# A change to a kernel

A Trainium2 kernel in Tile. Each change is traced through the code before it is run; then its result is given, and at the end why.

## The inputs

From the reference program:

~~~python
D_MODEL = 1024
BATCH = 1
SEQ = 512
DEPTH = 2
EXPAND = 2
MIX_WIDTH = EXPAND * D_MODEL
HG_WIDTH = MIX_WIDTH // 2
HG_HEAD_DIM = 128
HG_HEADS = HG_WIDTH // HG_HEAD_DIM
HG_CHUNK = 64
ATT_WIDTH = MIX_WIDTH - HG_WIDTH
ATT_HEAD_DIM = 64
ATT_HEADS = ATT_WIDTH // ATT_HEAD_DIM
ATT_KV_HEADS = max(1, ATT_HEADS // 8)
ATT_GROUP = ATT_HEADS // ATT_KV_HEADS
KV_WIDTH = ATT_KV_HEADS * ATT_HEAD_DIM
WINDOW = 128
ATT_BLOCK = 128
ATT_SCALE = 1.0 / math.sqrt(ATT_HEAD_DIM)
ROPE_THETA = 10000.0
NORM_EPS = 1e-6
NEG_INF = -1e30
LB_FLOOR = 1e-20
SPLIT_SIZES = (HG_WIDTH, HG_WIDTH, HG_WIDTH, HG_WIDTH, ATT_WIDTH, KV_WIDTH, KV_WIDTH, ATT_WIDTH)
IN_WIDTH = int(sum(SPLIT_SIZES))
SPLIT_POINTS = tuple(int(v) for v in np.cumsum(SPLIT_SIZES)[:-1])
kernel_name = "hymba_hgrn2_swa_sink_hybrid"
_drawn_inputs = setup_inputs
def setup_inputs(seed: int = 0) -> dict:
    key = jax.random.key(seed)
    ks = jax.random.split(key, 9)
    x = jax.random.normal(ks[0], (BATCH, SEQ, D_MODEL), dtype=jnp.float32)
    w_in = jax.random.normal(ks[1], (DEPTH, D_MODEL, IN_WIDTH), dtype=jnp.float32) * D_MODEL ** -0.5
    w_out = jax.random.normal(ks[2], (DEPTH, MIX_WIDTH, D_MODEL), dtype=jnp.float32) * MIX_WIDTH ** -0.5
    g_pre = 1.0 + 0.05 * jax.random.normal(ks[3], (DEPTH, D_MODEL), dtype=jnp.float32)
    g_post = 1.0 + 0.05 * jax.random.normal(ks[4], (DEPTH, D_MODEL), dtype=jnp.float32)
    lb_param = 0.1 * jax.random.normal(ks[5], (DEPTH, HG_WIDTH), dtype=jnp.float32)
    g_head = 1.0 + 0.05 * jax.random.normal(ks[6], (DEPTH, HG_HEAD_DIM), dtype=jnp.float32)
    sinks = jax.random.normal(ks[7], (DEPTH, ATT_HEADS), dtype=jnp.float32)
    return {"x": x, "w_in": w_in, "w_out": w_out, "g_pre": g_pre, "g_post": g_post,
            "lb_param": lb_param, "g_head": g_head, "sinks": sinks}
def setup_inputs(seed=0):
    import zlib
    import numpy as np
    out = dict(_drawn_inputs(seed))
    spreads = {}
    factors = {'lb_param': 7.75, 'sinks': 4.523}
    for name, (base, spread) in spreads.items():
        noise = np.random.default_rng([zlib.crc32(name.encode()), seed]).standard_normal(out[name].shape)
        drawn = base * np.exp(spread * noise) if base else spread * noise
        out[name] = jnp.asarray(drawn.astype(out[name].dtype))
    for name, factor in factors.items():
        out[name] = (out[name] * factor).astype(out[name].dtype)
    return out
~~~

## The kernel

This version passes the check below.

~~~python
from collections import deque
from contextlib import ExitStack
import numpy as np
import concourse.bass as bass
import concourse.tile as tile
from concourse import mybir
from concourse._compat import with_exitstack
F32 = mybir.dt.float32
F32R = mybir.dt.float32r
U8 = mybir.dt.uint8
AF = mybir.ActivationFunctionType
ALU = mybir.AluOpType
AX = mybir.AxisListType
D_MODEL = 1024
SEQ = 512
DEPTH = 2
NT = SEQ // 128
KT = D_MODEL // 128
HEADS = 8
ATT_HEADS = 16
SCALE = 1.0 / np.sqrt(64.0)
EPS = 1e-6
NEG = -1e30
FLOOR = 1e-20
NSLAB = 12
QA, IV, FQ, ZA, ZH = 0, 2, 4, 8, 10
W_BUFS = 9
RAW_BUFS = 3
HG_N = 28
VLAG = 4
DEFER = 18
PJ, SC = 3, 3
LEAD = 4
POOL_SLABS = (QA,)
FB = 8
QB = 4
TB = {"s": 3, "a": 2, "b": 2, "u": 1, "z0": 2, "z1": 1}
def merge(*streams):
    live = [[g, 0.0, float(total)] for g, total in streams]
    while live:
        s = min(live, key=lambda e: e[1] / e[2])
        try:
            s[1] += next(s[0]) or 1.0
        except StopIteration:
            live.remove(s)
def chain(*gens):
    for g in gens:
        yield from g
def pair(a, b):
    gens = [a, b]
    while gens:
        for g in list(gens):
            try:
                yield next(g)
            except StopIteration:
                gens.remove(g)
def drain(g):
    for _ in g:
        pass
@with_exitstack
def hybrid_kernel(ctx: ExitStack, tc: tile.TileContext, x, wkv, win, wout, g_pre, g_post, lbp, ghead, sinks,
                  ident_c, cos_f, sin_f, cos_t, sin_t, masks_c, out):
    nc = tc.nc
    P = 128
    const = ctx.enter_context(tc.tile_pool(name="const", bufs=1))
    wp = ctx.enter_context(tc.tile_pool(name="wp", bufs=W_BUFS))
    hp = ctx.enter_context(tc.tile_pool(name="hp", bufs=1))
    big = ctx.enter_context(tc.tile_pool(name="big", bufs=1))
    tp = ctx.enter_context(tc.tile_pool(name="tp", bufs=2))
    sm = ctx.enter_context(tc.tile_pool(name="sm", bufs=4))
    ps = ctx.enter_context(tc.tile_pool(name="ps", bufs=2, space=bass.MemoryType.PSUM))
    dr = ctx.enter_context(tc.tile_pool(name="dr", bufs=1, space=bass.MemoryType.DRAM))
    def pin(ins):
        return tc.keep_in_program_order(ins)
    def pj():
        return ps.tile([P, 512], F32, tag="pj", name="pj", bufs=PJ)
    def sc():
        return ps.tile([P, 512], F32, tag="sc", name="sc", bufs=SC)
    def ac():
        return ps.tile([P, 512], F32, tag="ac", name="ac", bufs=8 - PJ - SC)
    def tmp(tag, dt=F32, n=1):
        t = tp.tile([P, n, 512] if n > 1 else [P, 512], dt, tag=tag, name=tag, bufs=TB[tag])
        return t
    def const_tile(src, shape, dt, name):
        t = const.tile(shape, dt, name=name)
        nc.sync.dma_start(t, src)
        return t
    x_mid = dr.tile([SEQ, D_MODEL], F32, name="x_mid")
    pieces = []
    slab_first = {}
    def plan(key, srcs):
        slab_first[key] = (len(pieces), len(srcs))
        pieces.extend(srcs)
    def plan_in(l, s):
        plan(("in", l, s), [win[l, s, k * P:(k + 1) * P, :] for k in range(KT)])
    def plan_out(l, part):
        base = {"h0": 0, "h1": 4, "a0": 8, "a1": 12}[part]
        plan(("out", l, part), [wout[l, ch, (base + k) * P:(base + k + 1) * P, :] for ch in range(2) for k in range(4)])
    ORDER = ["kv", QA, QA + 1, IV, IV + 1, FQ, ZA, FQ + 1, "a0", FQ + 2, ZA + 1, FQ + 3, "a1", ZH, "h0", ZH + 1, "h1"]
    plan_order = [(l, s) for l in range(DEPTH) for s in ORDER]
    for l in range(1, DEPTH):
        i = plan_order.index((l, "kv"))
        plan_order.insert(i - 1, plan_order.pop(i))
    for l, s in plan_order:
        if s == "kv":
            plan(("kv", l), [wkv[l, 2 * k * P:2 * (k + 1) * P, :].rearrange("(a p) c -> p a c", a=2) for k in range(KT // 2)])
        elif isinstance(s, int):
            plan_in(l, s)
        else:
            plan_out(l, s)
    on_pool = set()
    for key, (first, n) in slab_first.items():
        if key[0] == "kv" or key[2] in POOL_SLABS:
            on_pool.update(range(first, first + n))
    kv_pieces = {slab_first["kv", l][0] + j: l for l in range(DEPTH) for j in range(KT // 2)}
    kv_room = {0}
    ahead = {("kv", l): sum(slab_first["out", l - 1, "h1"]) for l in range(1, DEPTH)}
    for l in range(DEPTH - 1):
        ahead["out", l, "h1"] = sum(slab_first["out", l, "h1"]) - KT - LEAD
    raws = {}
    conv = {}
    state = {"raw": 0, "conv": 0}
    def w_load(n):
        while state["raw"] < min(n, len(pieces)):
            i = state["raw"]
            src = pieces[i]
            t = wp.tile([P, 512], F32, tag="raw", name="raw", bufs=RAW_BUFS)
            nc.sync.dma_start(t.rearrange("p (a c) -> p a c", a=2) if len(src.shape) == 3 else t, src)
            raws[i] = t
            state["raw"] += 1
    def w_conv(n):
        w_load(n)
        while state["conv"] < min(n, len(pieces)):
            i = state["conv"]
            if i in kv_pieces and kv_pieces[i] not in kv_room:
                return
            w_load(i + RAW_BUFS)
            v = raws.pop(i)
            if i in kv_pieces:
                hi, lo = (big.tile([P, 512], F32R, tag="v", name="wkv", bufs=8) for _ in range(2))
            else:
                hi = wp.tile([P, 512], F32R, tag="whi", name="whi")
                lo = wp.tile([P, 512], F32R, tag="wlo", name="wlo")
            nc.scalar.copy(hi, v)
            (nc.gpsimd if i in on_pool and i % 2 else nc.vector).tensor_tensor(lo, v, hi.bitcast(F32), op=ALU.subtract)
            conv[i] = (hi, lo)
            state["conv"] += 1
    def mm3(o, sta, mov, start, stop):
        nc.tensor.matmul(o, lhsT=sta[1], rhs=mov[0], start=start, stop=False)
        nc.tensor.matmul(o, lhsT=sta[0], rhs=mov[1], start=False, stop=False)
        nc.tensor.matmul(o, lhsT=sta[0], rhs=mov[0], start=False, stop=stop)
    waiting = []
    emitted = set()
    def later(steps, key, fn):
        waiting.append([steps, key, fn])
    def run_first():
        _, key, fn = waiting.pop(0)
        fn()
        emitted.add(key)
    def ensure(key):
        while key not in emitted:
            run_first()
    class Unit:
        def __init__(self, key, ks, sta, mov, evac, needs, ncol):
            self.key, self.ks, self.sta, self.mov, self.evac, self.needs, self.ncol = key, list(ks), sta, mov, evac, needs, ncol
            self.i = 0
    units, active, turn, slab_steps, slab_done = deque(), [], [0], {}, {}
    def enqueue(key, specs, ncol=512):
        for ks, sta, mov, evac, needs in specs:
            units.append(Unit(key, ks, sta, mov, evac, needs, ncol))
            slab_steps[key] = slab_steps.get(key, 0) + len(units[-1].ks)
            slab_done.setdefault(key, 0)
    def step():
        if not active or (len(active) == 1 and units and 2 * (len(active[0].ks) - active[0].i) <= len(active[0].ks)):
            u = units.popleft()
            first, n = slab_first[u.key]
            w_conv(first + n)
            u.w = [conv[first + j] for j in range(n)]
            for key in u.needs:
                ensure(key)
            u.o = pj()[:, 0:u.ncol]
            active.append(u)
        u = active[turn[0] % len(active)]
        turn[0] += 1
        k = u.ks[u.i]
        mm3(u.o, u.sta(k, u.w), u.mov(k, u.w), u.i == 0, u.i == len(u.ks) - 1)
        u.i += 1
        for e in waiting:
            e[0] -= 1
        while waiting and waiting[0][0] <= 0:
            run_first()
        slab_done[u.key] += 1
        first, n = slab_first[u.key]
        w_conv(ahead.get(u.key, first + n) + slab_done[u.key] * KT // slab_steps[u.key] + LEAD)
        if u.i == len(u.ks):
            active.remove(u)
            u.evac(u.o)
    def remaining(key):
        return sum(len(u.ks) - u.i for u in list(active) + list(units) if slab_first[u.key][0] <= slab_first[key][0])
    def through(key):
        while slab_done[key] < slab_steps[key]:
            step()
            yield 1.0
    def until(cond):
        while not cond():
            step()
    def proj_tok(key, ops, ncol, evac, need):
        if ncol == 512:
            mov = lambda k, w: w[k]
        else:
            mov = lambda k, w: tuple(t[:, (k % 2) * ncol:(k % 2 + 1) * ncol] for t in w[k // 2])
        enqueue(key, [(range(KT), lambda k, w, tt=tt: ops(k, tt), mov, lambda o, tt=tt: evac(tt, o), [need + (tt,)])
                      for tt in range(NT)], ncol)
    def proj_feat(key, l, evac):
        enqueue(key, [(range(KT), lambda k, w, m=m: (w[k][0][:, m * P:(m + 1) * P], w[k][1][:, m * P:(m + 1) * P]),
                       lambda k, w: (hT[l][0][:, k, :], hT[l][1][:, k, :]), lambda o, m=m: evac(m, o),
                       [("h", l, tt) for tt in range(NT)]) for m in range(4)])
    hT = {}
    def split_psum(hi, lo, src):
        nc.scalar.copy(hi, src)
        nc.vector.tensor_tensor(lo, src, hi.bitcast(F32), op=ALU.subtract)
    def rstd_of(ss, n, width, tagname):
        t = sm.tile([P, n], F32, tag=tagname, name=tagname)
        nc.gpsimd.tensor_scalar(t, ss, 1.0 / width, EPS, op0=ALU.mult, op1=ALU.add)
        r = sm.tile([P, n], F32, tag=tagname + "r", name=tagname + "r")
        nc.gpsimd.tensor_tensor(r, t, mhalf[:, 0:n], op=ALU.pow)
        return r
    def rstd2(ss):
        t = sm.tile([P, 1], F32, tag="s1", name="s1")
        nc.vector.scalar_tensor_tensor(t, ss[:, 0:1], EPS, ss[:, 1:2], op0=ALU.add, op1=ALU.add)
        r = sm.tile([P, 1], F32, tag="r1", name="r1")
        nc.gpsimd.tensor_tensor(r, t, mhalf[:, 0:1], op=ALU.pow)
        return r
    def halves(tag):
        t = tmp(tag, n=2)
        return [t[:, 0], t[:, 1]]
    def load_g(g):
        t = halves("b")
        for c in range(2):
            nc.sync.dma_start(t[c], g[c * 512:(c + 1) * 512].partition_broadcast(P))
        return t
    def pre_norm(tt, xt, g, hT, key, defer=0):
        ss = sm.tile([P, 2], F32, tag="ss", name="ss")
        xn2 = big.tile([P, 2, 512], F32, tag="q", name="xn", bufs=QB)
        for c in range(2):
            junk = tmp("u")
            nc.scalar.activation(junk, xt[c], AF.Square, scale=1.0 / 32.0, accum_out=ss[:, c:c + 1])
        r = rstd2(ss)
        for c in range(2):
            xn = xn2[:, c]
            nc.vector.scalar_tensor_tensor(xn, xt[c], r, g[c], op0=ALU.mult, op1=ALU.mult)
            def rest(c=c, xn=xn):
                o = sc()
                for j in range(4):
                    pin(nc.tensor.transpose(o[:, j * P:(j + 1) * P], xn[:, j * P:(j + 1) * P], ident))
                ov = o.rearrange("p (k t) -> p k t", k=4)
                sl = (slice(None), slice(4 * c, 4 * c + 4), slice(tt * P, (tt + 1) * P))
                split_psum(hT[0][sl], hT[1][sl], ov)
            later(defer, key if c == 1 else None, rest)
            if not defer:
                run_first()
    def new_hT():
        return (hp.tile([P, KT, SEQ], F32R, tag="hhi", name="hhi"), hp.tile([P, KT, SEQ], F32R, tag="hlo", name="hlo"))
    def layer(l, last):
        hops = lambda k, tt: tuple(t[:, k, tt * P:(tt + 1) * P] for t in hT[l])
        kst, vst, rot, oa = [], [], [], []
        def kv_evac(tt, o):
            if tt == 0:
                for _ in range(2):
                    kst.append([big.tile([P, 512], F32R, tag="fk", name="kst", bufs=FB) for _ in range(2)])
                    vst.append(big.tile([P, NT, P], F32R, tag="fk", name="vst", bufs=FB))
                rot.append(big.tile([P, 2, 512], F32, tag="q", name="cs", bufs=QB))
                nc.sync.dma_start(rot[0][:, 0], cos_f)
                nc.sync.dma_start(rot[0][:, 1], sin_f)
            rk = tmp("s")
            raw = rk[:, 0:256]
            nc.scalar.copy(raw, o)
            k4 = raw[:, 0:128].rearrange("p (v d) -> p v d", v=2)
            x1, x2 = k4[:, :, 0:32], k4[:, :, 32:64]
            cb = kcos[:, tt, :].unsqueeze(1).broadcast_to([P, 2, 32])
            sb = ksin[:, tt, :].unsqueeze(1).broadcast_to([P, 2, 32])
            kk = rk[:, 256:512].rearrange("p (v d) -> p v d", v=2)
            m = sm.tile([P, 4, 2, 32], F32, tag="km", name="km", bufs=1)
            nc.vector.tensor_tensor(m[:, 0], x1, cb, op=ALU.mult)
            nc.vector.tensor_tensor(m[:, 1], x2, sb, op=ALU.mult)
            nc.vector.tensor_tensor(m[:, 2], x2, cb, op=ALU.mult)
            nc.vector.tensor_tensor(m[:, 3], x1, sb, op=ALU.mult)
            nc.vector.tensor_tensor(kk[:, :, 0:32], m[:, 0], m[:, 1], op=ALU.subtract)
            nc.vector.tensor_tensor(kk[:, :, 32:64], m[:, 2], m[:, 3], op=ALU.add)
            nc.scalar.copy(kk[:, :, 64:128], kk[:, :, 0:64])
            def rest():
                kt = sc()
                ts_ = slice(tt * P, (tt + 1) * P)
                for v in range(2):
                    pin(nc.tensor.transpose(kt[:, v * P:(v + 1) * P], kk[:, v, :], ident))
                for v in range(2):
                    split_psum(kst[v][0][:, ts_], kst[v][1][:, ts_], kt[:, v * P:(v + 1) * P])
            later(16, ("k", l, tt), rest)
            for v in range(2):
                vr = raw[:, 128 + 64 * v:192 + 64 * v]
                nc.scalar.copy(vst[v][:, tt, 0:64], vr)
                nc.vector.tensor_tensor(vst[v][:, tt, 64:128], vr, vst[v][:, tt, 0:64].bitcast(F32), op=ALU.subtract)
        qs = {}
        def qa_stream(s):
            hold = {}
            def evac(m, o):
                cosf, sinf = rot[0][:, 0], rot[0][:, 1]
                if m % 2 == 0:
                    hold["a"] = a = big.tile([P, 2, 512], F32, tag="oy", name="rot", bufs=6)
                    nc.vector.tensor_tensor(a[:, 0], o, cosf, op=ALU.mult)
                    nc.vector.tensor_tensor(a[:, 1], o, sinf, op=ALU.mult)
                    return
                g = 2 * s + m // 2
                a = hold["a"]
                b = big.tile([P, 2, 512], F32, tag="oy", name="rot", bufs=6)
                nc.vector.tensor_tensor(b[:, 0], o, sinf, op=ALU.mult)
                nc.vector.tensor_tensor(b[:, 1], o, cosf, op=ALU.mult)
                stack = dr.tile([2, 2, P, 512], F32, tag="stack", name="stack", bufs=4)
                nc.gpsimd.tensor_tensor(a[:, 0], a[:, 0], b[:, 0], op=ALU.subtract)
                nc.gpsimd.tensor_tensor(b[:, 1], b[:, 1], a[:, 1], op=ALU.add)
                for r, h in ((a[:, 0], b[:, 0]), (b[:, 1], a[:, 1])):
                    nc.scalar.copy(h.bitcast(F32R), r)
                    nc.vector.tensor_tensor(r.bitcast(F32R), r, h, op=ALU.subtract)
                for j, t in ((0, a), (1, b)):
                    nc.sync.dma_start(stack[j].rearrange("i p t -> p i t"), t)
                st = big.tile([P, 4, 512], F32R, tag="b8", name="qs", bufs=2)
                for row, j, i in ((0, 1, 0), (32, 0, 1), (64, 0, 0), (96, 1, 1)):
                    nc.sync.dma_start(st[row:row + 32].bitcast(F32), stack[j, i].rearrange("(h p) t -> p h t", h=4))
                qs[g] = st
            proj_feat(("in", l, QA + s), l, evac)
        am4 = amask.unsqueeze(1).broadcast_to([P, 4, P])
        am2 = amask.unsqueeze(1).broadcast_to([P, 2, P])
        def att_scores(g, n):
            v = g // 2
            q = qs[g]
            hs = slice(4 * g, 4 * g + 4)
            t_ = slice(n * P, (n + 1) * P)
            mx_ = sm.tile([P, 4], F32, tag="mx", name="mx")
            cur = []
            if n == 0:
                S = sc()
                for h in range(4):
                    for p in range(2):
                        pin(nc.tensor.matmul(S[:, h * P:(h + 1) * P], lhsT=q[:, h, t_], rhs=kst[v][p][:, 0:P],
                                         start=(h == 0 and p == 0), stop=(h == 3 and p == 1)))
                Sv = S.rearrange("p (h s) -> p h s", h=4)
                nc.vector.copy_predicated(Sv, am4, neg.unsqueeze(2).broadcast_to([P, 4, P]))
                nc.vector.tensor_reduce(mx_, Sv, axis=AX.X, op=ALU.max)
                cur = [Sv[:, h, :] for h in range(4)]
            else:
                for hp_ in range(2):
                    S = sc()
                    for h in range(2):
                        for p in range(2):
                            pin(nc.tensor.matmul(S[:, h * 256:(h + 1) * 256], lhsT=q[:, 2 * hp_ + h, t_],
                                             rhs=kst[v][p][:, (n - 1) * P:(n + 1) * P],
                                             start=(h == 0 and p == 0), stop=(h == 1 and p == 1)))
                    Sv = S.rearrange("p (h s) -> p h s", h=2)
                    nc.vector.copy_predicated(Sv[:, :, P:2 * P], am2, Sv[:, :, 0:P])
                    nc.vector.tensor_reduce(mx_[:, 2 * hp_:2 * hp_ + 2], Sv[:, :, P:2 * P], axis=AX.X, op=ALU.max)
                    cur += [Sv[:, h, P:2 * P] for h in range(2)]
            negm = sm.tile([P, 4], F32, tag="negm", name="negm")
            nc.vector.scalar_tensor_tensor(negm, mx_, -SCALE, nsnk[:, l, hs], op0=ALU.mult, op1=ALU.min)
            ds_ = sm.tile([P, 4], F32, tag="ds", name="ds")
            nc.vector.tensor_tensor(ds_, snk[:, l, hs], negm, op=ALU.add)
            pt = tmp("s")
            sums = sm.tile([P, 4], F32, tag="sums", name="sums")
            for h in range(4):
                nc.scalar.activation(pt[:, h * P:(h + 1) * P], cur[h], AF.Exp, bias=negm[:, h:h + 1], scale=SCALE,
                                     accum_out=sums[:, h:h + 1])
            es = sm.tile([P, 4], F32, tag="es", name="es")
            nc.scalar.activation(es, ds_, AF.Exp)
            nc.vector.tensor_tensor(sums, sums, es, op=ALU.add)
            nc.vector.reciprocal(sums, sums)
            pv = pt.rearrange("p (h s) -> p h s", h=4)
            nc.gpsimd.tensor_tensor(pv, pv, sums.unsqueeze(2).broadcast_to([P, 4, P]), op=ALU.mult)
            return pt
        def att_transpose(g, n, pt, odd):
            T = sc()
            for h in range(4):
                pin(nc.tensor.transpose(T[:, h * P:(h + 1) * P], pt[:, h * P:(h + 1) * P], ident))
            tt_ = tmp("a", F32R, 2)
            split_psum(tt_[:, 0], tt_[:, 1], T)
            if n == 0:
                return [(n, tt_[:, 0]), (n, tt_[:, 1])]
            terms = []
            for which in range(2):
                if which == 0:
                    d = big.tile([P, 2, 512], F32R, tag="oy", name="pcur", bufs=6) if odd else tmp("b", F32R, 2)
                else:
                    d = big.tile([P, 2, 512], F32R, tag="q", name="pprev", bufs=QB)
                sg = -1 if which == 0 else 1
                nc.gpsimd.affine_select(out=d.rearrange("p a (h t) -> p (a h) t", h=4),
                                        in_=tt_.bitcast(F32).rearrange("p a (h t) -> p (a h) t", h=4),
                                        pattern=[[0, 8], [-sg, P]], compare_op=ALU.is_ge, fill=0.0,
                                        base=-which, channel_multiplier=sg)
                terms += [(n - which, d[:, 0]), (n - which, d[:, 1])]
            return terms
        def att_value(g, n, terms):
            v = g // 2
            t_ = slice(n * P, (n + 1) * P)
            if g == len(oa):
                oa.append(big.tile([P, 2, 512], F32, tag="oy", name="oa", bufs=6))
            U = ac()
            for i, (blk, d) in enumerate(terms):
                pin(nc.tensor.matmul(U, lhsT=vst[v][:, blk, :], rhs=d, start=(i == 0), stop=(i == len(terms) - 1)))
            ul = tmp("u")
            nc.scalar.copy(ul[0:64, :], U[64:128, :])
            Uv = U.rearrange("p (a b t) -> p a b t", a=2, b=2)
            lv = ul.rearrange("p (a b t) -> p a b t", a=2, b=2)
            for b in range(2):
                nc.vector.tensor_tensor(oa[g][64 * b:64 * b + 64, :, t_], Uv[0:64, :, b, :], lv[0:64, :, b, :], op=ALU.add)
        def att_stream(steps):
            pts, terms = {}, {}
            n = len(steps)
            for tt in range(NT):
                ensure(("k", l, tt))
            for i in range(n + VLAG):
                if i < n:
                    until(lambda: steps[i][0] in qs)
                    pts[i] = att_scores(*steps[i])
                    yield 1.0
                if 2 <= i <= n + 1:
                    terms[i - 2] = att_transpose(*steps[i - 2], pts.pop(i - 2), i % 2)
                    yield 1.0
                if i >= VLAG:
                    att_value(*steps[i - VLAG], terms.pop(i - VLAG))
                    yield 1.0
        vt = {}
        def iv_stream(s):
            def evac(tt, o):
                t = big.tile([P, 512], F32, tag="v", name="vt", bufs=8)
                nc.scalar.copy(t, o)
                vt[s, tt] = t
            proj_tok(("in", l, IV + s), hops, 512, evac, ("h", l))
        fT, kT, qT = {}, {}, {}
        def fq_stream(p):
            def evac(m, o):
                h = 2 * p + m % 2
                if m < 2:
                    f = big.tile([P, 512], F32, tag="fk", name="f", bufs=FB)
                    k = big.tile([P, 512], F32, tag="fk", name="k", bufs=FB)
                    nc.scalar.activation(f, o, AF.Sigmoid)
                    nc.scalar.activation(k, o, AF.Sigmoid, scale=-1.0)
                    nc.vector.tensor_scalar(f, f, lb_a[:, l, h:h + 1], lb_b[:, l, h:h + 1], op0=ALU.mult, op1=ALU.add)
                    nc.gpsimd.tensor_scalar(k, k, lb_a[:, l, h:h + 1], lb_c[:, l, h:h + 1], op0=ALU.mult, op1=ALU.add)
                    fT[h], kT[h] = f, k
                else:
                    if m == 2:
                        qT["t"] = big.tile([P, 2, 512], F32, tag="q", name="q", bufs=QB)
                    qT[h] = qT["t"][:, m - 2]
                    nc.scalar.activation(qT[h], o, AF.Silu)
            proj_feat(("in", l, FQ + p), l, evac)
        on = {}
        def hgrn(h):
            f, k, q = fT.pop(h), kT.pop(h), qT.pop(h)
            A = a_tiles[h % 2]
            f4 = f.rearrange("p (b j) -> p b j", j=4)
            k4 = k.rearrange("p (b j) -> p b j", j=4)
            q4 = q.rearrange("p (b j) -> p b j", j=4)
            e, re = halves("a")
            e4 = e.rearrange("p (b j) -> p b j", j=4)
            re4 = re.rearrange("p (b j) -> p b j", j=4)
            nc.vector.tensor_scalar(e4[:, :, 1], f4[:, :, 2], 1e-10, None, op0=ALU.max)
            nc.vector.tensor_scalar(e4[:, :, 2], f4[:, :, 2], 1e10, 1.0, op0=ALU.mult, op1=ALU.min)
            nc.vector.tensor_tensor(e4[:, :, 0], e4[:, :, 1], f4[:, :, 1], op=ALU.mult)
            nc.vector.tensor_tensor(e4[:, :, 3], e4[:, :, 2], f4[:, :, 3], op=ALU.mult)
            nc.vector.reciprocal(re, e)
            qb, kb = halves("b")
            qb4 = qb.rearrange("p (b j) -> p b j", j=4)
            kb4 = kb.rearrange("p (b j) -> p b j", j=4)
            nc.vector.tensor_tensor(qb4[:, :, 0:2], q4[:, :, 0:2], re4[:, :, 0:2], op=ALU.mult)
            nc.vector.tensor_tensor(qb4[:, :, 2:4], q4[:, :, 2:4], e4[:, :, 2:4], op=ALU.mult)
            nc.vector.tensor_tensor(kb4[:, :, 0:2], k4[:, :, 0:2], e4[:, :, 0:2], op=ALU.mult)
            nc.vector.tensor_tensor(kb4[:, :, 2:4], k4[:, :, 2:4], re4[:, :, 2:4], op=ALU.mult)
            yield 5.0
            LB = sc()
            for n in range(NT):
                c = slice(n * P, (n + 1) * P)
                pin(nc.tensor.matmul(LB[:, c], lhsT=kb[:, c], rhs=qb[:, c], start=True, stop=True))
            nc.vector.copy_predicated(A.rearrange("p (n t) -> p n t", n=NT), bmask.unsqueeze(1).broadcast_to([P, NT, P]),
                                      LB.rearrange("p (n t) -> p n t", n=NT))
            yield 1.0
            w23 = sm.tile([P, P], F32, tag="w23", name="w23", bufs=2)
            s0 = sm.tile([P, P], F32, tag="s0", name="s0", bufs=2)
            nc.vector.tensor_tensor(w23, f4[:, :, 2], f4[:, :, 3], op=ALU.mult)
            nc.vector.tensor_tensor(s0, f4[:, :, 1], w23, op=ALU.mult)
            nc.gpsimd.tensor_tensor(k4[:, :, 2], k4[:, :, 2], f4[:, :, 3], op=ALU.mult)
            nc.gpsimd.tensor_tensor(k4[:, :, 1], k4[:, :, 1], w23, op=ALU.mult)
            nc.gpsimd.tensor_tensor(k4[:, :, 0], k4[:, :, 0], s0, op=ALU.mult)
            nc.vector.tensor_tensor(f4[:, :, 1], f4[:, :, 0], f4[:, :, 1], op=ALU.mult)
            nc.vector.tensor_tensor(f4[:, :, 2], f4[:, :, 1], f4[:, :, 2], op=ALU.mult)
            nc.vector.tensor_tensor(f4[:, :, 3], f4[:, :, 1], w23, op=ALU.mult)
            nc.vector.tensor_tensor(q, q, f, op=ALU.mult)
            qp, ks = q, k
            tot = f4[:, :, 3]
            yield 1.5
            for hh in (4, 8, 16, 32, 64):
                nb = SEQ // (2 * hh)
                qv = qp.rearrange("p (b two j) -> p b two j", two=2, j=hh)
                kv_ = ks.rearrange("p (b two j) -> p b two j", two=2, j=hh)
                if hh <= 16:
                    L = sc()
                    per = nb // NT
                    for n in range(NT):
                        pin(nc.tensor.matmul(L[:, n * 64:(n + 1) * 64], lhsT=ks[:, n * P:(n + 1) * P],
                                         rhs=qv[:, n * per:(n + 1) * per, 1, :], start=True, stop=True))
                    Av = A.rearrange("p (n b two j) -> p n b two j", n=NT, two=2, j=hh)[:, :, :, 1, :]
                    mv = lmask[hh].rearrange("p (b j) -> p b j", j=hh).unsqueeze(1).broadcast_to([P, NT, per, hh])
                    nc.vector.copy_predicated(Av, mv, L[:, 0:256].rearrange("p (n b j) -> p n b j", n=NT, j=hh))
                elif hh == 32:
                    L = sc()
                    for n in range(NT):
                        for b in range(2):
                            o_ = n * P + 64 * b
                            pin(nc.tensor.matmul(L[64 * b:64 * b + 32, n * 32:(n + 1) * 32], lhsT=ks[:, o_:o_ + 32],
                                             rhs=qp[:, o_ + 32:o_ + 64], start=True, stop=True))
                    Av = A.rearrange("p (n t) -> p n t", n=NT)
                    for b in range(2):
                        nc.scalar.copy(Av[64 * b:64 * b + 32, :, 64 * b + 32:64 * b + 64],
                                       L[64 * b:64 * b + 32, 0:128].rearrange("p (n t) -> p n t", n=NT))
                else:
                    L = sc()
                    for n in range(NT):
                        o_ = n * P
                        pin(nc.tensor.matmul(L[0:64, n * 64:(n + 1) * 64], lhsT=ks[:, o_:o_ + 64],
                                         rhs=qp[:, o_ + 64:o_ + 128], start=True, stop=True))
                    nc.scalar.copy(A.rearrange("p (n t) -> p n t", n=NT)[0:64, :, 64:128],
                                   L[0:64, 0:256].rearrange("p (n t) -> p n t", n=NT))
                tv = tot.rearrange("p (b two) -> p b two", two=2)
                nc.vector.tensor_tensor(qv[:, :, 1, :], qv[:, :, 1, :], tv[:, :, 0].unsqueeze(2).broadcast_to([P, nb, hh]), op=ALU.mult)
                nc.gpsimd.tensor_tensor(kv_[:, :, 0, :], kv_[:, :, 0, :], tv[:, :, 1].unsqueeze(2).broadcast_to([P, nb, hh]), op=ALU.mult)
                t2 = sm.tile([P, nb], F32, tag=f"tot{hh}", name=f"tot{hh}", bufs=2)
                nc.vector.tensor_tensor(t2, tv[:, :, 0], tv[:, :, 1], op=ALU.mult)
                tot = t2
                yield 1.0
            KP = sc()
            for n in range(NT - 1):
                pin(nc.tensor.transpose(KP[:, n * P:(n + 1) * P], ks[:, n * P:(n + 1) * P], ident))
            kst_ = tmp("u")
            nc.scalar.copy(kst_[:, 0:384], KP[:, 0:384])
            yield 1.0
            vs = [vt[h // 4, n][:, (h % 4) * P:(h % 4 + 1) * P] for n in range(NT)]
            SU = ac()
            for n in range(NT - 1):
                pin(nc.tensor.matmul(SU[:, n * P:(n + 1) * P], lhsT=kst_[:, n * P:(n + 1) * P], rhs=vs[n], start=True, stop=True))
            st = sm.tile([P, 3, P], F32, tag="st", name="st", bufs=2)
            nc.scalar.copy(st[:, 0], SU[:, 0:P])
            for n in range(1, NT - 1):
                nc.vector.scalar_tensor_tensor(st[:, n], st[:, n - 1], tot[:, n:n + 1], SU[:, n * P:(n + 1) * P],
                                               op0=ALU.mult, op1=ALU.add)
            yield 1.0
            O = ac()
            for n in range(NT):
                c = slice(n * P, (n + 1) * P)
                pin(nc.tensor.matmul(O[:, c], lhsT=A[:, c], rhs=vs[n], start=(n == 0), stop=False))
            for n in range(1, NT):
                c = slice(n * P, (n + 1) * P)
                pin(nc.tensor.matmul(O[:, c], lhsT=qp[:, c], rhs=st[:, n - 1], start=False, stop=(n == NT - 1)))
            Ov = O.rearrange("p (n t) -> p n t", n=NT)
            sq = tmp("s")
            nc.scalar.activation(sq, O, AF.Square)
            ss = sm.tile([P, 4], F32, tag="hss", name="hss")
            nc.vector.tensor_reduce(ss, sq.rearrange("p (n t) -> p n t", n=NT), axis=AX.X, op=ALU.add)
            r = rstd_of(ss, 4, P, "hr")
            nc.vector.tensor_tensor(q.rearrange("p (n t) -> p n t", n=NT), Ov, r.unsqueeze(2).broadcast_to([P, NT, P]), op=ALU.mult)
            on[h] = q
            yield 2.0
        ops_t = {}
        def new_ops(b, s):
            ops_t[b, s] = tuple(big.tile([P, 4, 512], F32R, tag="b8", name="ops", bufs=2) for _ in range(2))
        def za_stream(s):
            def evac(m, o):
                if m == 0:
                    new_ops("a", s)
                hi, lo = ops_t["a", s]
                z, g = tmp("z0"), tmp("z1")
                nc.scalar.activation(z, o, AF.Silu)
                nc.vector.tensor_tensor(g, z, oa[2 * s + m // 2][:, m % 2, :], op=ALU.mult)
                nc.scalar.copy(hi[:, m, :], g)
                nc.vector.tensor_tensor(lo[:, m, :], g, hi[:, m, :].bitcast(F32), op=ALU.subtract)
                emitted.update(("o", l, "a", s, tt) for tt in range(NT) if m == 3)
            proj_feat(("in", l, ZA + s), l, evac)
        def zh_stream(s):
            def evac(tt, o):
                if tt == 0:
                    new_ops("h", s)
                hi, lo = ops_t["h", s]
                z, g = tmp("z0"), tmp("z1")
                nc.scalar.activation(z, o, AF.Silu)
                t_ = slice(tt * P, (tt + 1) * P)
                for j in range(4):
                    nc.vector.tensor_tensor(g[:, j * P:(j + 1) * P], z[:, j * P:(j + 1) * P], on[4 * s + j][:, t_], op=ALU.mult)
                def rest():
                    T = sc()
                    for j in range(4):
                        pin(nc.tensor.transpose(T[:, j * P:(j + 1) * P], g[:, j * P:(j + 1) * P], ident))
                    Tv = T.rearrange("p (j t) -> p j t", j=4)
                    nc.scalar.activation(hi[:, :, t_], Tv, AF.Copy, scale=gh[:, l:l + 1])
                    nc.vector.scalar_tensor_tensor(lo[:, :, t_], Tv, gh[:, l:l + 1], hi[:, :, t_].bitcast(F32), op0=ALU.mult, op1=ALU.subtract)
                later(5, ("o", l, "h", s, tt), rest)
            proj_tok(("in", l, ZH + s), hops, 512, evac, ("h", l))
        yt = {}
        def wo_stream(b, s, final=None):
            def evac(o, tt, ch):
                if (b, s) == ("a", 0):
                    if ch == 0:
                        yt[tt] = big.tile([P, 2, 512], F32, tag="oy", name="y", bufs=6)
                    nc.scalar.copy(yt[tt][:, ch], o)
                else:
                    with tc.high_priority(200 if final else 0):
                        nc.vector.tensor_tensor(yt[tt][:, ch], o, yt[tt][:, ch], op=ALU.add)
                if final is not None:
                    final(tt, ch)
            enqueue(("out", l, f"{b}{s}"),
                    [(range(4 * ch, 4 * ch + 4), lambda k, w, tt=tt: tuple(t[:, k % 4, tt * P:(tt + 1) * P] for t in ops_t[b, s]),
                      lambda k, w: w[k], lambda o, tt=tt, ch=ch: evac(o, tt, ch), [("o", l, b, s, tt)])
                     for tt, ch in ([(tt, ch) for tt in range(NT) for ch in range(2)] if final else
                                    [(tt, ch) for ch in range(2) for tt in range(NT)])])
        hT2 = {}
        def final(tt, ch):
            if ch == 0:
                if tt == 0:
                    hT2["gpost"] = load_g(g_post[l])
                    if not last:
                        hT2["gpre"] = load_g(g_pre[l + 1])
                        hT[l + 1] = new_hT()
                hT2["x"] = halves("a")
                for c in range(2):
                    nc.sync.dma_start(hT2["x"][c], (x if l == 0 else x_mid)[tt * P:(tt + 1) * P, c * 512:(c + 1) * 512])
                hT2["ss"] = sm.tile([P, 2], F32, tag="ss", name="ss")
            xt, ss, y = hT2["x"], hT2["ss"], yt[tt]
            junk = tmp("u")
            nc.scalar.activation(junk, y[:, ch], AF.Square, scale=1.0 / 32.0, accum_out=ss[:, ch:ch + 1])
            if ch == 0:
                nc.gpsimd.tensor_tensor(y[:, 0], y[:, 0], hT2["gpost"][0], op=ALU.mult)
                return
            yg = tmp("s")
            nc.vector.tensor_tensor(yg, y[:, 1], hT2["gpost"][1], op=ALU.mult)
            r = rstd2(ss)
            for c, v in ((0, y[:, 0]), (1, yg)):
                nc.vector.scalar_tensor_tensor(xt[c], v, r, xt[c], op0=ALU.mult, op1=ALU.add)
                nc.sync.dma_start((out if last else x_mid)[tt * P:(tt + 1) * P, c * 512:(c + 1) * 512], xt[c])
            if not last:
                pre_norm(tt, xt, hT2["gpre"], hT[l + 1], ("h", l + 1, tt), DEFER)
        for s_ in ORDER:
            if s_ == "kv":
                proj_tok(("kv", l), hops, 256, kv_evac, ("h", l))
            elif isinstance(s_, str):
                wo_stream(s_[0], int(s_[1]), final if s_ == "h1" else None)
            else:
                for base, n, f in ((QA, 2, qa_stream), (IV, 2, iv_stream), (FQ, 4, fq_stream), (ZA, 2, za_stream), (ZH, 2, zh_stream)):
                    if base <= s_ < base + n:
                        f(s_ - base)
        def run():
            hg = lambda a: (pair(hgrn(a), hgrn(a + 1)), HG_N)
            rest = lambda key: (through(key), remaining(key))
            until(lambda: 3 in qs)
            for _ in range(2):
                step()
            merge((att_stream([(g, n) for g in range(4) for n in range(NT)]), 50), rest(("in", l, FQ)))
            merge(hg(0), rest(("in", l, FQ + 1)))
            merge(hg(2), rest(("in", l, FQ + 2)))
            merge(hg(4), rest(("out", l, "a1")))
            merge(hg(6), rest(("out", l, "h0")))
            kv_room.add(l + 1)
            drain(through(("out", l, "h1")))
        return run
    def x_tile(tt):
        t = halves("a") if tt < 2 else (lambda v: [v[:, 0], v[:, 1]])(big.tile([P, 2, 512], F32, tag="oy", name="x0", bufs=6))
        for c in range(2):
            nc.sync.dma_start(t[c], x[tt * P:(tt + 1) * P, c * 512:(c + 1) * 512])
        return t
    xts = [x_tile(0)]
    ident = const_tile(ident_c, [P, P], F32, "ident")
    mhalf = const.tile([P, 4], F32, name="mhalf")
    nc.vector.memset(mhalf, -0.5)
    gpre = load_g(g_pre[0])
    w_load(1)
    for tt in range(1, NT):
        xts.append(x_tile(tt))
        w_load(1 + tt)
    zero = tmp("z1")
    nc.vector.memset(zero, 0.0)
    warm = ac()
    for _ in range(6):
        nc.tensor.matmul(warm, lhsT=zero[:, 0:P], rhs=zero, start=True, stop=True)
    hT[0] = new_hT()
    for tt in range(NT):
        pre_norm(tt, xts[tt], gpre, hT[0], ("h", 0, tt))
    mraw = tmp("u")
    nc.sync.dma_start(mraw[:, 0:448], masks_c)
    masks = const.tile([P, 448], U8, name="masks")
    nc.vector.tensor_copy(masks, mraw[:, 0:448])
    amask, bmask = masks[:, 0:128], masks[:, 128:256]
    lmask = {4: masks[:, 256:320], 8: masks[:, 320:384], 16: masks[:, 384:448]}
    kcos = const_tile(cos_t, [P, NT, 32], F32, "kcos")
    ksin = const_tile(sin_t, [P, NT, 32], F32, "ksin")
    neg = const.tile([P, 1], F32, name="neg")
    nc.vector.memset(neg, NEG)
    gh = const_tile(ghead.rearrange("l d -> d l"), [P, DEPTH], F32, "gh")
    snk = const.tile([P, DEPTH, ATT_HEADS], F32, name="snk")
    nc.sync.dma_start(snk, sinks.rearrange("l h -> (l h)").partition_broadcast(P))
    nsnk = const.tile([P, DEPTH, ATT_HEADS], F32, name="nsnk")
    nc.vector.tensor_scalar(nsnk, snk, -1.0, None, op0=ALU.mult)
    a_tiles = [const.tile([P, 512], F32, name=f"a_st{i}") for i in range(2)]
    for t in a_tiles:
        nc.gpsimd.memset(t, 0.0)
    lp = const_tile(lbp.rearrange("p l h -> p (l h)"), [P, DEPTH * HEADS], F32, "lp")
    lpv = lp.rearrange("p (l h) -> p l h", l=DEPTH)
    mx = const.tile([P, HEADS], F32, name="lb_mx")
    nc.vector.tensor_tensor(mx, lpv[:, 0], lpv[:, 1], op=ALU.max)
    le = const.tile([P, DEPTH, HEADS], F32, name="lb_e")
    for l in range(DEPTH):
        nc.vector.tensor_tensor(le[:, l], lpv[:, l], mx, op=ALU.subtract)
    nc.scalar.activation(le, le, AF.Exp)
    den0 = const.tile([P, HEADS], F32, name="lb_den")
    nc.vector.tensor_tensor(den0, le[:, 0], le[:, 1], op=ALU.add)
    nc.vector.reciprocal(den0, den0)
    for l in range(DEPTH):
        nc.vector.tensor_tensor(le[:, l], le[:, l], den0, op=ALU.mult)
    lb = const.tile([P, DEPTH, HEADS], F32, name="lb")
    nc.vector.tensor_tensor(lb[:, 0], le[:, 0], le[:, 0], op=ALU.subtract)
    nc.vector.tensor_tensor(lb[:, 1], le[:, 0], le[:, 1], op=ALU.add)
    nc.vector.tensor_tensor(lb[:, 1], lb[:, 1], le[:, 0], op=ALU.subtract)
    lb_a = const.tile([P, DEPTH, HEADS], F32, name="lb_a")
    nc.vector.tensor_scalar(lb_a, lb, -1.0, 1.0, op0=ALU.mult, op1=ALU.add)
    lb_b = const.tile([P, DEPTH, HEADS], F32, name="lb_b")
    nc.vector.tensor_scalar(lb_b, lb, FLOOR, None, op0=ALU.max)
    lb_c = const.tile([P, DEPTH, HEADS], F32, name="lb_c")
    nc.vector.tensor_tensor(lb_c, lb, lb_b, op=ALU.subtract)
    for run in [layer(l, l == DEPTH - 1) for l in range(DEPTH)]:
        run()
def _tables():
    half = 32
    inv = np.float32(10000.0) ** (-np.arange(half, dtype=np.float32) / np.float32(half))
    ang = np.arange(SEQ, dtype=np.float32)[:, None] * inv[None, :].astype(np.float32)
    c, s = np.cos(ang).astype(np.float32), np.sin(ang).astype(np.float32)
    cf = np.ascontiguousarray(np.tile(c.T, (4, 1)))
    sf = np.ascontiguousarray(np.tile(s.T, (4, 1)))
    ct = np.ascontiguousarray(c.reshape(NT, 128, half).transpose(1, 0, 2))
    st = np.ascontiguousarray(s.reshape(NT, 128, half).transpose(1, 0, 2))
    i = np.arange(128)
    am = (i[None, :] > i[:, None]).astype(np.float32)
    bm = ((i[:, None] // 4 == i[None, :] // 4) & (i[:, None] <= i[None, :])).astype(np.float32)
    lm = []
    for h in (4, 8, 16):
        t = i.reshape(-1, 2, h)[:, 1, :].reshape(-1)
        lm.append(((i[:, None] // (2 * h) == t[None, :] // (2 * h)) & (i[:, None] % (2 * h) < h)).astype(np.float32))
    return [np.eye(128, dtype=np.float32), cf, sf, ct, st, np.concatenate([am, bm] + lm, axis=1)]
def _layout(inp):
    x = np.ascontiguousarray(inp["x"].reshape(SEQ, D_MODEL))
    w = inp["w_in"]
    q_h, f_h, i_h, z_h = (w[:, :, j * 1024:(j + 1) * 1024] for j in range(4))
    q_a, k_a, v_a, z_a = w[:, :, 4096:5120], w[:, :, 5120:5248], w[:, :, 5248:5376], w[:, :, 5376:6400]
    wkv = np.ascontiguousarray(np.concatenate([k_a, v_a], axis=2))
    qa = q_a.reshape(DEPTH, D_MODEL, 4, 4, 2, 32).transpose(0, 1, 2, 4, 3, 5).reshape(DEPTH, D_MODEL, 1024)
    fq = np.stack([f_h.reshape(DEPTH, D_MODEL, 4, 256), q_h.reshape(DEPTH, D_MODEL, 4, 256)], axis=3).reshape(DEPTH, D_MODEL, 2048)
    win = np.concatenate([qa, i_h, fq, z_a, z_h], axis=2)
    win = np.ascontiguousarray(win.reshape(DEPTH, D_MODEL, NSLAB, 512).transpose(0, 2, 1, 3))
    wout = np.ascontiguousarray(inp["w_out"].reshape(DEPTH, 2048, 2, 512).transpose(0, 2, 1, 3))
    lbp = np.ascontiguousarray(inp["lb_param"].reshape(DEPTH, HEADS, 128).transpose(2, 0, 1))
    return [x, wkv, win, wout, inp["g_pre"], inp["g_post"], lbp, inp["g_head"], inp["sinks"]]
def kernel(**inputs):
    import concourse.bacc as _bacc
    from concourse.bass_utils import run_bass_kernel_spmd as _run
    inputs = {k: np.ascontiguousarray(v) for k, v in inputs.items()}
    nc = _bacc.Bacc("TRN2", target_bir_lowering=False, num_devices=1)
    names = ["x", "wkv", "win", "wout", "g_pre", "g_post", "lbp", "g_head", "sinks",
             "ident", "cos_f", "sin_f", "cos_t", "sin_t", "masks"]
    arrays, args = {}, []
    for name, a in zip(names, _layout(inputs) + _tables()):
        a = np.ascontiguousarray(a)
        arrays[f"in_{name}_dram"] = a
        args.append(nc.dram_tensor(f"in_{name}_dram", a.shape, mybir.dt.from_np(a.dtype), kind="ExternalInput").ap())
    args.append(nc.dram_tensor("out_0_dram", (SEQ, D_MODEL), F32, kind="ExternalOutput").ap())
    with tile.TileContext(nc) as tc:
        hybrid_kernel(tc, *args)
    r = _run(nc, [arrays], core_ids=[0])
    return r.results[0]["out_0_dram"].reshape(1, SEQ, D_MODEL)
~~~

## The check

Each version is built for the chip and then run in the instruction-level simulator with its race detector on. The run must end, and the outputs must be finite and agree with the reference within bounds. A version can fail by a data race, a semaphore race, a deadlock, NaN or inf, wrong values, a read of memory that it has not written, or a refusal by the build. The simulator fills memory that was never written with NaN and refuses most reads of bytes that still belong to an earlier tile. Tile gives a tile its slot at its first write; tiles of one tag take their slots in the order in which the code first writes them, while other ready work may be reordered; a deadlock over slots is found when the kernel is built. The race detector takes semaphore waits and drains, with what follows from them, as order. Queue order serves between TensorE's matmuls and transposes, except in the row-tile case below; on another engine it does not order a compute instruction's write after an earlier compute instruction's read, whatever the distance. It also counts as data races, when nothing orders them, two engines on one PSUM bank and 32-partition quadrant, reads included; two matmuls from different row tiles of one tiling mode into one bank and quadrant; and two Pool instructions in which different Q7 cores both read or both write the same 16 partitions, the cores being counted from each operand's start partition. A wait on an engine's compute instruction covers its earlier compute instructions. Most reads of SBUF or PSUM bytes last written under another tensor's name are refused, padding included.

## Change 1, to the kernel above

~~~diff
--- before.py
+++ after.py
@@ -74,8 +74,13 @@
         return tc.keep_in_program_order(ins)
     def pj():
         return ps.tile([P, 512], F32, tag="pj", name="pj", bufs=PJ)
+    sc_tiles = [ps.tile([P, 512], F32, tag=f"sc{i}", name=f"sc{i}", bufs=1) for i in range(SC)]
+    sc_turn = [0]
+    for t in sc_tiles:
+        nc.vector.memset(t, 0.0)
     def sc():
-        return ps.tile([P, 512], F32, tag="sc", name="sc", bufs=SC)
+        sc_turn[0] += 1
+        return sc_tiles[sc_turn[0] % SC]
     def ac():
         return ps.tile([P, 512], F32, tag="ac", name="ac", bufs=8 - PJ - SC)
     def tmp(tag, dt=F32, n=1):
@@ -476,8 +481,9 @@
             yield 5.0
             LB = sc()
             for n in range(NT):
-                c = slice(n * P, (n + 1) * P)
-                pin(nc.tensor.matmul(LB[:, c], lhsT=kb[:, c], rhs=qb[:, c], start=True, stop=True))
+                for b in range(2):
+                    c = slice(n * P + 64 * b, n * P + 64 * b + 64)
+                    pin(nc.tensor.matmul(LB[64 * b:64 * b + 64, c], lhsT=kb[:, c], rhs=qb[:, c], start=True, stop=True))
             nc.vector.copy_predicated(A.rearrange("p (n t) -> p n t", n=NT), bmask.unsqueeze(1).broadcast_to([P, NT, P]),
                                       LB.rearrange("p (n t) -> p n t", n=NT))
             yield 1.0
@@ -501,10 +507,12 @@
                 kv_ = ks.rearrange("p (b two j) -> p b two j", two=2, j=hh)
                 if hh <= 16:
                     L = sc()
-                    per = nb // NT
+                    per, half = nb // NT, nb // NT // 2
                     for n in range(NT):
-                        pin(nc.tensor.matmul(L[:, n * 64:(n + 1) * 64], lhsT=ks[:, n * P:(n + 1) * P],
-                                         rhs=qv[:, n * per:(n + 1) * per, 1, :], start=True, stop=True))
+                        for b in range(2):
+                            o_, blk = n * P + 64 * b, n * per + b * half
+                            pin(nc.tensor.matmul(L[64 * b:64 * b + 64, n * 64 + 32 * b:n * 64 + 32 * b + 32], lhsT=ks[:, o_:o_ + 64],
+                                             rhs=qv[:, blk:blk + half, 1, :], start=True, stop=True))
                     Av = A.rearrange("p (n b two j) -> p n b two j", n=NT, two=2, j=hh)[:, :, :, 1, :]
                     mv = lmask[hh].rearrange("p (b j) -> p b j", j=hh).unsqueeze(1).broadcast_to([P, NT, per, hh])
                     nc.vector.copy_predicated(Av, mv, L[:, 0:256].rearrange("p (n b j) -> p n b j", n=NT, j=hh))
@@ -522,11 +530,12 @@
                 else:
                     L = sc()
                     for n in range(NT):
-                        o_ = n * P
-                        pin(nc.tensor.matmul(L[0:64, n * 64:(n + 1) * 64], lhsT=ks[:, o_:o_ + 64],
+                        o_, b, m = n * P, n % 2, n // 2
+                        pin(nc.tensor.matmul(L[64 * b:64 * b + 64, m * 64:(m + 1) * 64], lhsT=ks[:, o_:o_ + 64],
                                          rhs=qp[:, o_ + 64:o_ + 128], start=True, stop=True))
-                    nc.scalar.copy(A.rearrange("p (n t) -> p n t", n=NT)[0:64, :, 64:128],
-                                   L[0:64, 0:256].rearrange("p (n t) -> p n t", n=NT))
+                    Av = A.rearrange("p (m b t) -> p m b t", m=NT // 2, b=2)
+                    for b in range(2):
+                        nc.scalar.copy(Av[0:64, :, b, 64:128], L[64 * b:64 * b + 64, 0:128].rearrange("p (m t) -> p m t", m=NT // 2))
                 tv = tot.rearrange("p (b two) -> p b two", two=2)
                 nc.vector.tensor_tensor(qv[:, :, 1, :], qv[:, :, 1, :], tv[:, :, 0].unsqueeze(2).broadcast_to([P, nb, hh]), op=ALU.mult)
                 nc.gpsimd.tensor_tensor(kv_[:, :, 0, :], kv_[:, :, 0, :], tv[:, :, 1].unsqueeze(2).broadcast_to([P, nb, hh]), op=ALU.mult)
~~~

### Trace

1. The diff, hunk by hunk.
- Hunk 1: `sc()` stops making a fresh tile of tag "sc" (bufs=3). It hands out three fixed tiles `sc0..sc2`, [128,512] fp32, each zeroed by `nc.vector.memset`, in rotation by `sc_turn`. This touches every caller of `sc()`.
- Hunk 2: `LB` is written as 64×64 diagonal blocks, partitions `64b:64b+64`, columns `n*128+64b:+64`.
- Hunk 3: `L` for hh 4, 8, 16 is written as 64×32 blocks, partitions `64b:`, columns `n*64+32b:+32`.
- Hunk 4: for hh=64, `L` is packed on both partition halves; two ScalarE copies go into `A`.

2. Space and legality of hunk 1. Banks: pj 3, sc0..sc2 3, ac 8−3−3=2, total 8. An fp32 VectorE memset into PSUM is a 4-byte write, which is legal. The three memsets hit different banks and wait on nothing. No wait is removed by hand: release of a slot becomes Tile's write-after-read tracking on one tensor name.

3. The new hazard of hunk 1. A fixed tile is overwritten in trace order. Does any `sc()` result have a reader traced after three further `sc()` calls? Each holder in turn:
- `pre_norm.rest`: `o` is transposed into and read by `split_psum` inside `rest`.
- `kv_evac.rest`: `kt` likewise.
- `att_scores`, n>0: two tiles, for example turn 7 → sc1, turn 8 → sc2. They stay live in `cur` until the four Exp activations, and only `sm.tile` and `tmp` calls lie between. Two of three tiles are in use, and they differ.
- `att_transpose`: `T` is read at once by `split_psum`.
- `hgrn`: `LB` is read by `copy_predicated` before `yield 1.0`; each `L` is read before its `yield`; `KP` is copied to `kst_` before its `yield`.
- `zh_stream.rest`: `T` is read inside `rest`.
None of these bodies calls `step`, `ensure` or `run_first` between the write and the read, so no deferred `rest` takes a turn in the middle. No tile is reused while live.

4. Ordering on the fixed tiles. A TensorE write after an earlier ScalarE or VectorE read of the same tile is a cross-engine pair on one tensor, which Tile serializes by bank. Such a wait points from a later-traced instruction to an earlier-traced one. The `pin` chain is also in trace order. With no "sc" slot left to wait for, these edges all point backwards in the trace and close no cycle among themselves. Slot waits of other tags see extra edges, but these too point backwards in the trace.

5. Accumulation flags with reused banks. In `att_scores` only the first matmul has `start`, and it covers 128 partitions. The Trainium skill, "PSUM — Partial Sum Buffer", states that such a matmul clears the written-bits of the whole bank on the quadrants it writes, and a later matmul overwrites where the bit is clear. So head 1, p=0 overwrites old data and p=1 adds. All new matmuls are `start=True, stop=True` and overwrite their own block; the bits they clear belong to finished blocks, whose data stays.

6. Hunk 2 by hand. n=0,b=0: `LB[0:64, 0:64]` = kb[:,0:64]ᵀ·qb[:,0:64]. n=0,b=1: `LB[64:128, 64:128]`. n=2,b=1: `LB[64:128, 320:384]`. n=3,b=1: `LB[64:128, 448:512]`. K is 128 from partition 0, so there is one row tile; M=64 starts at partition 0 or 64, a legal column tile, like `L[64 * b:64 * b + 32` in the hh=32 branch. Partition 64+i is token n*128+64+i, as before. `bmask` selects `i // 4 == j // 4`, which always lies in one 64 half, so every selected element is freshly computed.

7. The unwritten quarters of `LB`. `copy_predicated` reads all of `LB`, including `LB[0:64, 64:128]`, which no new matmul writes. Who wrote those bytes under that name? The memset of hunk 1 wrote the whole tile as `sc{i}`, and all later writers use the same name. The stale values are zeros, transposes, scores, or `NEG` = −1e30 at worst. Overflow in fresh products: `kb` and `qb` are scaled by at most about 1e10 or so each, and the new products are a subset of the old ones. The mask is 0 in these quarters, so `A` keeps its value there.

8. Hunk 3 by hand. hh=4: nb=64, per=16, half=8. n=0,b=1: o_=64, blk=8, rhs `qv[:, 8:16, 1, :]` is 8×4=32 columns, tokens 68–71 … 124–127, into `L[64:128, 32:64]`. In the old layout block 8 sat at column 8×4=32, so the place matches. hh=8: nb=32, per=8, half=4; n=2,b=0: blk=16, 4×8=32 columns, `L[0:64, 128:160]`, tokens from 16×16=256. hh=16: nb=16, per=4, half=2; n=3,b=1: o_=448, blk=14, blocks 14–15 are tokens 448–511, into `L[64:128, 224:256]`. `lmask` selects `i // (2h) == t // (2h)` with 2h ≤ 32, inside one half. The skipped blocks are read but masked, and step 7's memset covers them.

9. Hunk 4 by hand. n=0: b=0,m=0, `L[0:64, 0:64]`. n=1: b=1,m=0, `L[64:128, 0:64]`. n=2: `L[0:64, 64:128]`. n=3: `L[64:128, 64:128]`. `A` viewed as (m b t) has column m*256+b*128+t, so n=2m+b. Copy b=1 moves `L[64:128]` m=0 to `A[0:64, 192:256]` (n=1) and m=1 to `A[0:64, 448:512]` (n=3). Shapes are [64,2,64] on both sides. A ScalarE copy from partitions 64–127 to 0–63 changes only the start partition, both at quadrant starts, the form of `nc.scalar.copy(ul[0:64, :], U[64:128, :])`. The names `b`, `m`, `half` rebound in `hgrn` are not read later with an older meaning; `kst_`, `vs` and `O` use `n` and `h`. The two copies write disjoint columns, both on ScalarE, after the matmuls they read.

10. Bank collisions. Both halves of one bank are written from different column tiles of a single row tile, which the Trainium skill, "PSUM — Partial Sum Buffer", allows on disjoint partitions. ScalarE and VectorE readers of one `sc` tile in `split_psum` are chained through `hi`, and across uses by Tile's same-bank serialization.

11. Weighing. No certain fault turned up. Possible but unsupported by the printed lines: a build-time cycle between the `pin` order and slot waits of other tags, or a missed same-bank pair on the long-lived tiles. The riskiest new access is the full-tile read of `LB` and `L[:, 0:256]` by `copy_predicated` over blocks that are no longer computed; `nc.vector.memset(t, 0.0)` on the fixed, same-named tiles closes it, and the masks discard the stale values. The version is expected to pass.

Verdict before the run: it passes the check (chance of passing: 85 in 100).

### Result

The version passed the check. It also gave the right result on a Trainium2 chip.

## Why change 1 passed

A near version read memory that it had not written, or went out of bounds:

~~~text
RuntimeError: Attempt to read data for psum tensor sc_2335 (id: 102) accessed memory that's potentially conflicting with
  - sc_1981 (line 78, id: 87)
~~~

From that version to this one:

~~~diff
--- before.py
+++ after.py
@@ -75,6 +75,11 @@
     def pj():
         return ps.tile([P, 512], F32, tag="pj", name="pj", bufs=PJ)
+    sc_tiles = [ps.tile([P, 512], F32, tag=f"sc{i}", name=f"sc{i}", bufs=1) for i in range(SC)]
+    sc_turn = [0]
+    for t in sc_tiles:
+        nc.vector.memset(t, 0.0)
     def sc():
-        return ps.tile([P, 512], F32, tag="sc", name="sc", bufs=SC)
+        sc_turn[0] += 1
+        return sc_tiles[sc_turn[0] % SC]
     def ac():
         return ps.tile([P, 512], F32, tag="ac", name="ac", bufs=8 - PJ - SC)
~~~

The change computes only the diagonal blocks of `LB` and `L`, yet `copy_predicated` still takes `LB.rearrange("p (n t) -> p n t", n=NT)` and `L[:, 0:256]` whole. `LB[0:64, 64:128]` and `L[0:64, 32:64]` are read although no matmul of that use writes them. The deciding rule comes from the check: most reads of bytes last written under another tensor's name are refused.

Making `sc_tiles` once closes this: every use of a bank carries the same name, and `nc.vector.memset(t, 0.0)` has written all its bytes before the first read. `bmask` (blocks of 4 tokens) and `lmask` (blocks of at most 32) select nothing outside a 64-token half, so the stale values never reach `A`.

The near version keeps `ps.tile([P, 512], F32, tag="sc", name="sc", bufs=SC)`, a new tensor per call. Its message says a read of sc_2335 met memory of sc_1981, an earlier tile of that tag. It does not name the instruction; likely it is the `copy_predicated` on `LB`, the first such read. The same reads stand in the original kernel, where 128-partition matmuls filled all 512 columns of `LB` and 256 of `L`.

Rotation is safe because each `sc()` result is read before three further calls; `att_scores` holds two at most. Fixed tiles without the memset: not run.

The trace in hindsight. Two side remarks of step 7 are wrong, without effect on the verdict. The scale of `qb` and `kb` is not bounded near 1e10 by the code: `e4[:, :, 0]` and `e4[:, :, 3]` take a further factor of `f`, which is floored only at 1e-20, so `re` may reach about 1e30; that the new products are a subset of the old ones still holds. The list of stale values leaves out products of earlier `L` uses, such as `L[0:64, 64:128]` of the hh=64 branch; the masks discard these too. Steps 7 and 8 decided it: they found the full-tile reads over skipped blocks and closed them with the fixed names, the memset and the masks; the near version's refusal fits that risk. Step 3 closed the reuse hazard that the fixed tiles add. Step 4's remark on slot waits of other tags rested on a guess about the builder, and step 11 kept it open along with a missed same-bank pair. The pass settles both for this build: no cycle was found and no race was reported. The chip run gave the right result with the partition-shifted ScalarE copy of step 9.

To carry over. When matmuls are shrunk to sub-blocks of a PSUM tile while a masked copy still reads the whole tile, list the skipped blocks and check who wrote them under that tile's name, and that the mask discards them. If the tiles become fixed and rotate, check that every result is read before its turn comes round.
